# A change to a kernel

A Trainium2 kernel in Tile for eight cores. Each change is traced through the code before it is run; then its result is given, and at the end why.

## The inputs

From the reference program:

~~~python
D_MODEL = 1024
BATCH = 1
SEQ = 512
DEPTH = 1
N_META = 16
CHUNK = 128
PAD = CHUNK - N_META
RET_HEADS = 4
RET_DK = D_MODEL // RET_HEADS
RET_DV = 2 * RET_DK
SB_HEADS = D_MODEL // 64
SB_DH = 64
D_FF = -(-8 * D_MODEL // (3 * 256)) * 256
ROPE_BASE = 10000.0
NORM_EPS = 1e-6
GN_EPS = 1e-5
PROJ_SPLIT = (
    RET_HEADS * RET_DK,
    RET_HEADS * RET_DK,
    RET_HEADS * RET_DV,
    RET_HEADS * RET_DV,
    SB_HEADS * SB_DH,
    SB_HEADS * SB_DH,
    SB_HEADS * SB_DH,
    D_MODEL,
    D_MODEL,
)
PROJ_WIDTH = sum(PROJ_SPLIT)
kernel_name = "hybrid_retention_stickbreaking_block"
_drawn_inputs = setup_float32
def setup_float32(seed: int = 0) -> dict:
    key = jax.random.key(0)
    ks = jax.random.split(key, 12)
    f32 = jnp.float32
    nrm = lambda k, shape, fan: jax.random.normal(k, shape, f32) * (fan ** -0.5)
    gain = lambda k: 1.0 + 0.02 * jax.random.normal(k, (DEPTH, D_MODEL), f32)
    return {
        "x": jax.random.normal(ks[0], (BATCH, SEQ, D_MODEL), f32),
        "meta_tokens": jax.random.normal(ks[1], (N_META, D_MODEL), f32),
        "w_in": nrm(ks[2], (DEPTH, D_MODEL, PROJ_WIDTH), D_MODEL),
        "w_ret_out": nrm(ks[3], (DEPTH, RET_HEADS * RET_DV, D_MODEL), RET_HEADS * RET_DV),
        "w_sb_out": nrm(ks[4], (DEPTH, SB_HEADS * SB_DH, D_MODEL), SB_HEADS * SB_DH),
        "w_out": nrm(ks[5], (DEPTH, D_MODEL, D_MODEL), D_MODEL),
        "w_ffn_in": nrm(ks[6], (DEPTH, D_MODEL, 2 * D_FF), D_MODEL),
        "w_ffn_out": nrm(ks[7], (DEPTH, D_FF, D_MODEL), D_FF),
        "norm_mix_pre": gain(ks[8]),
        "norm_mix_post": gain(ks[9]),
        "norm_ffn_pre": gain(ks[10]),
        "norm_ffn_post": gain(ks[11]),
    }
def setup_float32(seed=0):
    import zlib
    import numpy as np
    out = dict(_drawn_inputs(seed))
    spreads = {}
    factors = {'norm_mix_post': 3.466, 'norm_ffn_pre': 3.518, 'norm_ffn_post': 4.904}
    for name, (base, spread) in spreads.items():
        noise = np.random.default_rng([zlib.crc32(name.encode()), seed]).standard_normal(out[name].shape)
        drawn = base * np.exp(spread * noise) if base else spread * noise
        out[name] = __import__('jax').numpy.asarray(drawn.astype(out[name].dtype))
    for name, factor in factors.items():
        out[name] = (out[name] * factor).astype(out[name].dtype)
    return out
def setup_inputs():
    return {k: jnp.asarray(v).astype(jnp.bfloat16) for k, v in setup_float32(0).items()}
~~~

## The kernel

This version passes the check below.

~~~python
import numpy as np
import ml_dtypes
from concourse import mybir, bass
from concourse.libnrt import PhysicalAddress, get_dma_mask_from_physical, logical_to_physical_core_id
AF = mybir.ActivationFunctionType
ALU = mybir.AluOpType
BF = mybir.dt.bfloat16
F32 = mybir.dt.float32
ALL = [list(range(8))]
NEG = -1.0e30
def input_shard_spec():
    return {}
def _tables():
    bf = ml_dtypes.bfloat16
    half = 128
    inv = 10000.0 ** (-np.arange(half, dtype=np.float64) / half)
    pos = np.concatenate([np.arange(512) + 16, np.arange(16)]).astype(np.float64)
    ang = inv[:, None] * pos[None, :]
    rot = np.concatenate([np.cos(ang), np.sin(ang)], axis=1)
    decay = np.zeros((4, 128, 1024))
    s = np.arange(128)[:, None].astype(np.float64)
    t = np.arange(512)[None, :].astype(np.float64)
    for h in range(4):
        lg = np.log1p(-(2.0 ** (-5.0 - h)))
        decay[h, :, :512] = np.where(t >= s, np.exp(lg * np.maximum(t - s, 0)), 0.0) / 16.0
        decay[h, :16, 512:] = np.exp(lg * (16 + t - s[:16])) / 16.0
    i = np.arange(128)
    ident = np.eye(128)
    tri = -(i[:, None] >= i[None, :]).astype(np.float64)
    ones = -np.ones((128, 128))
    mask = np.where(i[:, None] >= i[None, :], NEG, 0.0)
    quad = (i[:, None] % 32 == i[None, :] % 32).astype(np.float64)
    sel = np.zeros((128, 256))
    for a in range(2):
        for q in range(4):
            sel[4 * a + q, 128 * a + 32 * q:128 * a + 32 * q + 32] = 1.0
    pair = (i[:, None] % 64 == i[None, :] % 64).astype(np.float64)
    seg = lambda n: np.concatenate([np.full((n, 16), v) for v in (1, 0, 2, 0)], axis=1)
    trim = np.zeros((128, 64))
    trim[0:16, 0:16] = trim[32:48, 32:48] = tri[:16, :16]
    mats = np.concatenate([ident, tri, ones, mask, trim, -1.0 * (seg(128) == 1), -1.0 * (seg(128) == 2), np.zeros((128, 64)), pair, quad, sel], axis=1)
    return rot.astype(bf), decay.astype(bf), mats.astype(bf)
def kernel(tc, ins, outs):
    nc = tc.nc
    rot_np, decay_np, mats_np = _tables()
    rot_d = nc.inline_tensor(rot_np, name="rot_tab")
    decay_d = nc.inline_tensor(decay_np, name="decay_tab")
    mats_d = nc.inline_tensor(mats_np, name="mats_tab")
    pid = nc.sync.partition_id()
    head = pid // 2
    x, meta = ins["x"], ins["meta_tokens"]
    w_in = ins["w_in"]
    import contextlib
    with contextlib.ExitStack() as es:
        es.enter_context(tc.manual_schedule(engines={mybir.EngineType.PE, mybir.EngineType.Activation, mybir.EngineType.DVE, mybir.EngineType.Pool, mybir.EngineType.SP}))
        pool = es.enter_context(tc.sbuf_pool(name="sb", bufs=1))
        ps = es.enter_context(tc.psum_pool(name="ps", bufs=8))
        tags = {"scr": "kq", "xown": "xm", "th": "w_sq", "yc": "w_sk", "sgo": "w_sv", "kraw": "td", "sbr": "ysT", "gt": "td",
                "h2T": "wz", "xs": "t0", "xbuf": "t0", "h2allB": "t4", "w_qk": "t4", "w_fo1": "w_ro", "w_fo2": "w_so", "scr2": "hnT", "w_f": "spaT", "rallA": "t6", "rallB": "t7",
                "r1": "t6", "r2": "t7", "actA": "r3", "krc": "tb", "qrc": "tb", "krs": "tc", "qrs": "tc", "ysnd": "rot",
                "diag": "tb", "trawA": "skT", "trawB": "grawA", "rbA": "tc", "rbB": "qr"}
        def T(shape, dt, name):
            return pool.tile(shape, dt, name=name, tag=tags.get(name, name))
        def P(shape=(128, 512), dt=F32):
            return ps.tile(list(shape), dt, name="bank", tag="bank")
        load = nc.sync.dma_start
        def after(ld, other):
            tc.add_manual_dep(ld.ins, other.ins.name, mybir.DependencyInfo(mybir.DependencyClass.Sync, mybir.DependencyReason.DATA), reason="load after exchange")
        mats = T([128, 10, 128], BF, "mats")
        xs = T([128, 4, 1024], BF, "xs")
        load(out=xs[:, 0, :], in_=x[0, 0:128, :])
        nc.scalar.dma_start(out=mats[:, 0, :], in_=mats_d[:, 0:128])
        for c in range(1, 4):
            load(out=xs[:, c, :], in_=x[0, 128 * c:128 * (c + 1), :])
        xm = T([48, 1024], BF, "xm")
        nc.gpsimd.memset(xm[:], 0.0)
        nc.scalar.dma_start(out=xm[0:16, :], in_=meta[:, :])
        nc.scalar.dma_start(out=xm[32:48, :], in_=meta[:, :])
        ident, tri, nones, mask = (mats[:, i, :] for i in range(4))
        qsel = [mats[:8, 8 + a, :] for a in range(2)]
        trim = mats[:64, 4, 0:64]
        nonem = (mats[:, 4, 64:128], mats[:, 5, 0:64])
        gpre = T([128, 8], BF, "gpre")
        nc.scalar.dma_start(out=gpre[:], in_=ins["norm_mix_pre"][0, :].rearrange("(k p) -> p k", p=128))
        def wload(name, col0, n, mult):
            t = T([128, 8, n], BF, name)
            load(out=t[:], in_=w_in[0, :, bass.ds(mult * n + col0, n)].rearrange("(k p) c -> p k c", p=128))
            return t
        w_sq = T([128, 8, 128], BF, "w_sq")
        for a in range(2):
            load(out=w_sq[:, 4 * a:4 * a + 4, :], in_=w_in[0, 512 * a:512 * a + 512, bass.ds(pid * 128 + 6144, 128)].rearrange("(k p) c -> p k c", p=128))
        w_sk = wload("w_sk", 7168, 128, pid)
        load(out=mats[:, 1:10, :], in_=mats_d[:, 128:1280].rearrange("p (a b) -> p a b", a=9))
        w_sv = wload("w_sv", 8192, 128, pid)
        w_qk = T([128, 8, 256], BF, "w_qk")
        load(out=w_qk[:], in_=w_in[0, :, bass.ds((pid + 1) % 2 * 1024 + head * 256, 256)].rearrange("(k p) c -> p k c", p=128))
        rot = T([128, 2, 528], BF, "rot")
        load(out=rot[:], in_=rot_d[:, :].rearrange("p (a t) -> p a t", a=2))
        w_rv = wload("w_rv", 2048, 256, pid)
        dec = T([128, 2, 512], BF, "dec")
        load(out=dec[:], in_=decay_d[bass.ds(head, 1), :, :].rearrange("o p (a t) -> p (o a) t", a=2))
        w_rg = wload("w_rg", 4096, 256, pid)
        w_g = T([128, 8, 256], BF, "w_g")
        load(out=w_g[:], in_=w_in[0, :, bass.ds(pid % 2 * 1024 + pid // 2 * 256 + 9216, 256)].rearrange("(k p) c -> p k c", p=128))
        xown = T([64, 1024], BF, "xown")
        for a in range(2):
            load(out=xown[32 * a:32 * a + 32, :], in_=x[0, bass.ds(pid * 32 + 256 * a, 32), :])
        grow = T([8, 256], BF, "grow")
        load(out=grow[0:4, :], in_=ins["norm_mix_post"][0, :].rearrange("(q c) -> q c", q=4))
        load(out=grow[4:8, :], in_=ins["norm_ffn_post"][0, :].rearrange("(q c) -> q c", q=4))
        gffn = T([128, 8], BF, "gffn")
        load(out=gffn[:], in_=ins["norm_ffn_pre"][0, :].rearrange("(k p) -> p k", p=128))
        wz = T([128, 512], BF, "wz")
        nc.vector.memset(wz[:], 0.0)
        def warm(n):
            b = P()
            for i in range(n):
                nc.tensor.matmul(b[:], lhsT=wz[:, 0:128], rhs=wz[:], start=i == 0, stop=i == n - 1)
        warm(8)
        nhalf = T([128, 8], F32, "nhalf")
        nc.gpsimd.memset(nhalf[:], -0.5)
        hnT = T([128, 8, 560], BF, "hnT")
        junk = T([128, 1024], BF, "junk")
        junk2 = T([128, 1024], BF, "junk2")
        gpf = T([128, 8], F32, "gpf")
        nc.vector.tensor_copy(gpf[:], gpre[:])
        tiny = T([128, 1], F32, "tiny")
        nc.gpsimd.memset(tiny[:], 0.0)
        nc.scalar.activation(tiny[:], tiny[:], AF.Softplus)
        ssq = T([128, 5], F32, "ssq")
        nc.gpsimd.memset(ssq[:], 1.0)
        identf = T([128, 128], F32, "identf")
        pts = [P((128, 2, 512), BF) for _ in range(4)]
        ptm = P((128, 8, 48), BF)
        def square(eng, src, p, c):
            if eng == "a":
                nc.scalar.activation(junk[:p], src, AF.Square, accum_out=ssq[:p, c:c + 1])
            else:
                nc.vector.scalar_tensor_tensor(junk2[:p], src, 1.0, src, op0=ALU.mult, op1=ALU.mult, accum_out=ssq[:p, c:c + 1])
        for c in range(4):
            for k in range(8):
                nc.tensor.transpose(pts[k // 2][:, k % 2, 128 * c:128 * c + 128], xs[:, c, 128 * k:128 * k + 128], ident)
        for k in range(8):
            nc.tensor.transpose(ptm[:, k, :], xm[:, 128 * k:128 * k + 128], ident[:48, :48])
        square("a", xs[:, 0, :], 128, 0)
        square("d", xs[:, 1, :], 128, 1)
        square("a", xs[:, 2, :], 128, 2)
        for k in range(8):
            if k % 2 == 0:
                nc.scalar.activation(hnT[:, k, 0:512], pts[k // 2][:, k % 2, :], AF.Copy, scale=gpf[:, k:k + 1])
            else:
                nc.vector.tensor_scalar(hnT[:, k, 0:512], pts[k // 2][:, k % 2, :], gpf[:, k:k + 1], None, op0=ALU.mult)
        square("d", xs[:, 3, :], 128, 3)
        square("a", xm[:], 48, 4)
        nc.vector.tensor_tensor(hnT[:, :, 512:560], ptm[:], gpre[:].unsqueeze(2).to_broadcast([128, 8, 48]), op=ALU.mult)
        nc.gpsimd.tensor_copy(identf[:], ident)
        quadm = T([128, 128], F32, "quadm")
        nc.gpsimd.tensor_copy(quadm[:], mats[:, 7, :])
        ms5 = T([128, 5], F32, "ms5")
        rs5 = T([128, 5], F32, "rs5")
        rsq = T([128, 5], F32, "rsq")
        nc.vector.tensor_scalar(ms5[:], ssq[:], 1.0 / 1024, 1e-6, op0=ALU.mult, op1=ALU.add)
        nc.gpsimd.tensor_tensor(rs5[:], ms5[:], nhalf[:, 0:5], op=ALU.pow)
        def projT(w, lo, with_meta=False):
            b = P()
            for k in range(8):
                nc.tensor.matmul(b[:], lhsT=w[:, k, lo:lo + 128], rhs=hnT[:, k, 0:512], start=k == 0, stop=k == 7)
            m = None
            if with_meta:
                m = P((128, 16))
                for k in range(8):
                    nc.tensor.matmul(m[:], lhsT=w[:, k, lo:lo + 128], rhs=hnT[:, k, 512:528], start=k == 0, stop=k == 7)
            return b, m
        def vproj(w, n, mm):
            per = 512 // n
            out = []
            for g in range(4 // per):
                b = P((128, per, n))
                for i in range(per):
                    c = g * per + i
                    for k in range(8):
                        nc.tensor.matmul(b[:, i, :], lhsT=hnT[:, k, 128 * c:128 * c + 128], rhs=w[:, k, :], start=k == 0, stop=k == 7)
                out.append(b)
            m = P((mm, n))
            for k in range(8):
                nc.tensor.matmul(m[:], lhsT=hnT[:, k, 512:512 + mm], rhs=w[:, k, :], start=k == 0, stop=k == 7)
            return out, m
        def halfproj(w, a):
            b = P((128, 2, 256))
            for e in range(2):
                for k in range(8):
                    nc.tensor.matmul(b[:, e, :], lhsT=w[:, k, 128 * e:128 * e + 128], rhs=hnT[:, k, 256 * a:256 * a + 256], start=k == 0, stop=k == 7)
            return b
        sent = {}
        def exchange(cc, n, dst, src, **pattern):
            sent[n] = cc, cc.remote_dma_broadcast_einops(dst, src, remote_sem=cc.sems[int(n[1:])], **pattern), dst
            return cc.last_trigger
        def receive(*ns):
            for n in ns:
                cc, i, dst = sent[n]
                cc.wait_inc(cc.sems[int(n[1:])], i, acquire=[dst])
        A2A = dict(rearrange="R p e S f -> S p R e f")
        own2 = lambda t: t.rearrange("p e (s f) -> p e s f", s=8)
        ysall = T([128, 8, 2, 32], BF, "ysall")
        gall = [T([128, 8, 2, 32], BF, "gall" + n) for n in "AB"]
        yall = [T([128, 8, 2, 32], BF, "yall" + n) for n in "AB"]
        tall = [T([128, 8, 2, 32], BF, "tall" + n) for n in "AB"]
        kq = T([128, 2, 1056], BF, "kq")
        cm1 = tc.collective(replica_groups=ALL, shared_outs=[t[:] for t in [ysall, yall[0], tall[0], gall[0]]] + [kq[:, 1, :]], sems=5)
        cc1 = cm1.__enter__()
        bq, _ = projT(w_sq, 0)
        rsb = T([128, 512], F32, "rsb")
        br = P()
        bk, m = projT(w_sk, 0, True)
        (bv,), msv = vproj(w_sv, 128, 48)
        for c in range(4):
            nc.tensor.matmul(br[:, 128 * c:128 * c + 128], lhsT=rs5[:, c:c + 1].to_broadcast([128, 128]), rhs=identf[:], start=True, stop=True)
        brm = P((128, 16))
        nc.tensor.matmul(brm[:], lhsT=rs5[:16, 4:5].to_broadcast([16, 128]), rhs=identf[:16, :16], start=True, stop=True)
        nc.scalar.activation(rsb[:], br[:], AF.Copy)
        rsbm = T([128, 16], F32, "rsbm")
        nc.scalar.activation(rsbm[:], brm[:], AF.Copy)
        nc.vector.tensor_tensor(rsq[:], rs5[:], rs5[:], op=ALU.mult)
        sqT = T([128, 512], BF, "sqT")
        nc.vector.scalar_tensor_tensor(sqT[:], bq[:], 0.125, rsb[:], op0=ALU.mult, op1=ALU.mult)
        skT = T([128, 512], BF, "skT")
        nc.vector.tensor_tensor(skT[:], bk[:], rsb[:], op=ALU.mult)
        skm = T([128, 64], BF, "skm")
        nc.gpsimd.memset(skm[:], 0.0)
        for h in range(2):
            nc.vector.tensor_tensor(skm[64 * h:64 * h + 64, 32 * h:32 * h + 16], m[64 * h:64 * h + 64, :], rsbm[64 * h:64 * h + 64, :], op=ALU.mult)
        sv = T([128, 5, 128], BF, "sv")
        nc.gpsimd.memset(sv[:, 0, :], 0.0)
        for c in range(4):
            nc.vector.tensor_scalar(sv[:, 1 + c, :], bv[:, c, :], rs5[:, c:c + 1], None, op0=ALU.mult)
        for h in range(2):
            nc.vector.tensor_scalar(sv[32 * h:32 * h + 16, 0, 64 * h:64 * h + 64], msv[32 * h:32 * h + 16, 64 * h:64 * h + 64], rs5[32 * h:32 * h + 16, 4:5], None, op0=ALU.mult)
        kraw = T([128, 2, 528], BF, "kraw")
        for i in range(2):
            b, m = projT(w_qk, 128 * i, True)
            nc.scalar.activation(kraw[:, i, 0:512], b[:], AF.Copy)
            nc.vector.tensor_copy(kraw[:, i, 512:528], m[:])
        tcos = T([128, 2, 528], BF, "krc")
        tsin = T([128, 2, 528], BF, "krs")
        own = kq[:, 0, :].rearrange("p (a t) -> p a t", a=2)
        kr = T([128, 2, 640], BF, "kr")
        qr = T([128, 2, 512], BF, "qr")
        nc.gpsimd.memset(kr[:, :, 528:640], 0.0)
        nc.vector.tensor_tensor(tcos[:], kraw[:], rot[:, 0:1, :].to_broadcast([128, 2, 528]), op=ALU.mult)
        nc.vector.tensor_tensor(tsin[:], kraw[:], rot[:, 1:2, :].to_broadcast([128, 2, 528]), op=ALU.mult)
        nc.vector.tensor_tensor(own[:, 0, :], tcos[:, 0, :], tsin[:, 1, :], op=ALU.subtract)
        rotated = nc.vector.tensor_tensor(own[:, 1, :], tcos[:, 1, :], tsin[:, 0, :], op=ALU.add)
        def phys(arm, r):
            return logical_to_physical_core_id(arm.logical - arm.logical % 8 + r, arm.node_id_4, trn_type="TRN2")
        def send(cc, n, arm, r, src, dst):
            pd = phys(arm, r)
            mask = get_dma_mask_from_physical(arm.pa.phys, pd)
            pa = PhysicalAddress.from_phys(pd)
            cc.remote_dma_fused([bass.RemoteDMATransfer(dma_engine_mask=mask, src=bass.Src(src), dst=bass.Dst(dst, rid=pa.rid, pnc=pa.pnc, write_sem=cc.sems[n].sem))])
        def lanes(arm, r, to):
            return bin(get_dma_mask_from_physical(phys(arm, r), phys(arm, to))).count("1")
        for arm in tc.SwitchCoreId([mybir.EngineType.Pool]):
            me = arm.logical % 8
            send(cc1, 1, arm, me ^ 1, kq[:, 0, :], kq[:, 1, :])
            cc1.wait_inc(cc1.sems[1], lanes(arm, me ^ 1, me), acquire=[kq[:, 1, :]])
        w_ro = T([128, 16, 1024], BF, "w_ro")
        w_so = T([128, 8, 1024], BF, "w_so")
        w_o = T([128, 8, 1024], BF, "w_o")
        w_fo = [T([128, 8, 1024], BF, "w_fo0")]
        wf = ins["w_ffn_out"][0].rearrange("(r q) c -> q r c", q=352)
        def rows(t, src, k0, n=4):
            return load(out=t[:, k0:k0 + n, :], in_=src[0, 128 * k0:128 * (k0 + n), :].rearrange("(k p) c -> p k c", p=128))
        vpid = nc.vector.partition_id()
        def kq_select():
            nc.vector.tensor_copy(kr[:, :, 0:528], kq[:, bass.ds(vpid % 2, 1), :].rearrange("p o (a t) -> p (o a) t", a=2))
            nc.vector.tensor_copy(qr[:], kq[:, bass.ds((vpid + 1) % 2, 1), :].rearrange("p o (a t) -> p (o a) t", a=2)[:, :, 0:512])
        def q0(j):
            return max(j - 1, 0) * 128
        def nrow(j):
            return 16 if j == 0 else 128
        banks = [[(0, 1, 0)], [(1, 1, 0)], [(0, 2, 0), (0, 4, 384)], [(1, 2, 0), (1, 4, 384)], [(0, 3, 0)], [(1, 3, 0)]]
        where = {(h, j): (i, lo) for i, bk in enumerate(banks) for h, j, lo in bk}
        wide = [512, 512, 512, 512, 256, 256]
        spaT = T([128, 14, 512], BF, "spaT")
        sp, aT = spaT[:, 0:7, :], spaT[:, 7:14, :]
        def view(t, h, j, lo, hi):
            i, c = where[h, j]
            return t[:, i, c + lo - q0(j):c + hi - q0(j)]
        def zmm(group, tiles, final):
            todo = [(t, e) for t, i in zip(tiles, group) for e in banks[i]]
            todo.sort(key=lambda te: te[1][2])
            for t, (h, j, lo) in todo:
                n = 512 - q0(j)
                k0 = 128 * (j - 1)
                nc.tensor.matmul(t[:, lo:lo + n], lhsT=skT[64 * h:64 * h + 64, k0:k0 + 128], rhs=sqT[64 * h:64 * h + 64, q0(j):512], start=lo == 0, stop=False)
            for t, (h, j, lo) in todo:
                nc.tensor.matmul(t[:, lo:lo + 128], lhsT=ident, rhs=mask, start=False, stop=final and (lo > 0 or j != 2))
        def soft(group):
            tiles = [P() for _ in group]
            zmm(group, tiles, True)
            for t, i in zip(tiles, group):
                nc.scalar.activation(sp[:, i, 0:wide[i]], t[:, 0:wide[i]], AF.Softplus)
        def zmeta(stop):
            t = P()
            nc.tensor.matmul(t[:64, :], lhsT=skm[:], rhs=sqT[:], start=True, stop=stop)
            return t
        soft((0, 1, 2, 3, 4, 5))
        t = zmeta(True)
        nc.scalar.activation(sp[:64, 6, :], t[:64, :], AF.Softplus)
        nc.scalar.activation(tiny[:], tiny[:], AF.Exp)
        r3 = T([128, 2, 512], BF, "r3")
        r2 = T([128, 2, 512], BF, "r2")
        r1 = T([128, 2, 512], BF, "r1")
        for h in range(2):
            for dst, j, src in ((r3, 3, None), (r2, 2, r3), (r1, 1, r2)):
                a0, a1 = q0(j), q0(j) + 128
                nc.vector.tensor_copy(dst[:, h, a0:a1], view(sp, h, j, a0, a1))
                other = view(sp, h, 4, 384, 512) if src is None else src[:, h, a1:512]
                nc.vector.tensor_tensor(dst[:, h, a1:512], view(sp, h, j, a1, 512), other, op=ALU.add)
        def attn(group):
            tiles = [P() for _ in group]
            zmm(group, tiles, False)
            for t, i in zip(tiles, group):
                for h, j, lo in banks[i]:
                    n = 512 - q0(j)
                    nc.tensor.matmul(t[:, lo:lo + n], lhsT=tri, rhs=sp[:, i, lo:lo + n], start=False, stop=j == 4)
                    if j < 4:
                        src, t0 = {1: (r2, 128), 2: (r3, 256), 3: (None, 384)}[j]
                        rhs = view(sp, h, 4, 384, 512) if src is None else src[:, h, t0:512]
                        nc.tensor.matmul(t[:, lo + t0 - q0(j):lo + n], lhsT=nones, rhs=rhs, start=False, stop=j != 2)
                nc.scalar.activation(aT[:, i, 0:wide[i]], t[:, 0:wide[i]], AF.Exp)
        def attn_meta():
            t = zmeta(False)
            nc.tensor.matmul(t[:64, :], lhsT=trim, rhs=sp[:64, 6, :], start=False, stop=False)
            for h in range(2):
                nc.tensor.matmul(t[:64, :], lhsT=nonem[h], rhs=r1[:, h, :], start=False, stop=h == 1)
            nc.scalar.activation(aT[:64, 6, :], t[:64, :], AF.Exp)
        marks = {}
        xo = T([128, 2, 256], BF, "xo")
        gmf = T([128, 2, 256], BF, "gmf")
        gmp, gfp = gmf[:, 0, :], gmf[:, 1, :]
        sso = T([64, 1], F32, "sso")
        mso, rso, rsh, r2n = (T([128, 2], F32, n) for n in ("mso", "rso", "rsh", "r2n"))
        sso2 = T([64, 2], F32, "sso2")
        nc.gpsimd.memset(sso2[:], 0.0)
        csum = T([128, 2], F32, "csum")
        def own_norm():
            nc.vector.scalar_tensor_tensor(junk2[:64, :], xown[:], 1.0, xown[:], op0=ALU.mult, op1=ALU.mult, accum_out=sso[:])
            for a in range(2):
                nc.vector.tensor_copy(sso2[32 * a:32 * a + 32, a:a + 1], sso[32 * a:32 * a + 32])
            bo = P((128, 2))
            nc.tensor.matmul(bo[:], lhsT=quadm[:64, :], rhs=sso2[:], start=True, stop=True)
            nc.vector.tensor_scalar(csum[:], bo[:], 1024e-6, None, op0=ALU.add)
            nc.vector.tensor_scalar(mso[:], csum[:], 1.0 / 1024, None, op0=ALU.mult)
            nc.gpsimd.tensor_tensor(rso[:], mso[:], nhalf[:, 0:2], op=ALU.pow)
            nc.vector.tensor_scalar(rsh[:], rso[:], 0.5, None, op0=ALU.mult)
            nc.vector.scalar_tensor_tensor(r2n[:], rso[:], -1.0 / 512, rso[:], op0=ALU.mult, op1=ALU.mult)
        def own_rows():
            bx = P((128, 2, 256))
            for a in range(2):
                for q in range(4):
                    nc.tensor.matmul(bx[32 * q:32 * q + 32, a, :], lhsT=ident[:64, 32 * a:32 * a + 32], rhs=xown[:, 256 * q:256 * q + 256], start=True, stop=True, tile_position=(0, 32 * q))
            bgain = P((128, 2, 256))
            for a in range(2):
                nc.tensor.matmul(bgain[:, a, :], lhsT=qsel[a], rhs=grow[:], start=True, stop=True)
            nc.scalar.activation(xo[:], bx[:], AF.Copy)
            nc.scalar.activation(gmf[:], bgain[:], AF.Copy)
        rv = T([128, 5, 256], BF, "rv")
        nc.gpsimd.memset(rv[:, 0, :], 0.0)
        def rv_meta():
            m = P((16, 256))
            for k in range(8):
                nc.tensor.matmul(m[:], lhsT=hnT[:, k, 512:528], rhs=w_rv[:, k, :], start=k == 0, stop=k == 7)
            nc.scalar.activation(rv[:16, 0, :], m[:], AF.Copy)
        def rv_mm(b, c, ks=range(8)):
            for k in ks:
                nc.tensor.matmul(b[:, c % 2, :], lhsT=hnT[:, k, 128 * c:128 * c + 128], rhs=w_rv[:, k, :], start=k == 0, stop=k == 7)
        def rv_copy(a, b):
            nc.scalar.activation(rv[:, 1 + 2 * a:3 + 2 * a, :], b[:], AF.Copy)
        graw = [T([128, 2, 256], BF, "graw" + n) for n in "AB"]
        th = T([128, 2, 512], BF, "th")
        sgo = T([128, 2, 512], BF, "sgo")
        rsh_b = lambda a: rsb[:, 256 * a:256 * a + 256].unsqueeze(1).to_broadcast([128, 2, 256])
        def gate_send(a, b):
            marks['g', a] = nc.vector.tensor_tensor(graw[a][:], b[:], rsh_b(a), op=ALU.mult)
            return exchange(*((cc2, "b8") if a else (cc1, "a0")), gall[a][:], own2(graw[a][:]), **A2A)
        def gate_own(a):
            g = gall[a][:].rearrange("p r e f -> p (r e f)")
            nc.scalar.activation(th[:, a, :], g, AF.Tanh, scale=0.5)
            marks['go', a] = nc.vector.scalar_tensor_tensor(sgo[:, a, :], th[:, a, :], 1.0, g, op0=ALU.add, op1=ALU.mult)
        traw = [T([128, 2, 256], BF, "traw" + n) for n in "AB"]
        gt = T([128, 2, 256], F32, "gt")
        def merge_gate(a, b):
            nc.vector.tensor_tensor(gt[:], b[:], rsh_b(a), op=ALU.mult)
            marks["t", a] = nc.scalar.activation(traw[a][:], gt[:], AF.Tanh, scale=0.5)
            return exchange(*((cc2, "b7") if a else (cc1, "a2")), tall[a][:], own2(traw[a][:]), **A2A)
        sc = T([128, 5, 512], BF, "sc")
        parts = {0: [[(0, 0, 256), (1, 0, 256)], [(2, 128, 256)]],
                 1: [[(0, 256, 512), (1, 256, 512)], [(2, 256, 512), (3, 256, 512)], [(4, 384, 512)]]}
        ysnd = T([128, 2, 2, 256], BF, "ysnd")
        def scores_mm(a):
            for part in parts[a]:
                bank = P()
                lo = 0
                for j, t0, t1 in part:
                    k0 = 512 if j == 0 else 128 * (j - 1)
                    for i in range(2):
                        nc.tensor.matmul(bank[:, lo:lo + t1 - t0], lhsT=kr[:, i, k0:k0 + 128], rhs=qr[:, i, t0:t1], start=i == 0, stop=i == 1)
                    lo += t1 - t0
                yield part, bank
        def scores(a, banks):
            for part, bank in banks:
                lo = 0
                for j, t0, t1 in part:
                    n = t1 - t0
                    d = dec[:, 1, t0:t1] if j == 0 else dec[:, 0, t0 - q0(j):t1 - q0(j)]
                    marks['s', a] = nc.vector.scalar_tensor_tensor(sc[:, j, t0:t1], bank[:, lo:lo + n], rsq[:, (j + 4) % 5:(j + 4) % 5 + 1], d, op0=ALU.mult, op1=ALU.mult)
                    lo += n
        def ret_out(a):
            bank = P((128, 2, 256))
            js = [(j, t0, t1) for part in parts[a] for j, t0, t1 in part]
            for e in range(2):
                for j, t0, t1 in js:
                    nc.tensor.matmul(bank[:, e, t0 - 256 * a:t1 - 256 * a], lhsT=rv[:, j, 128 * e:128 * e + 128], rhs=sc[:, j, t0:t1], start=j == 0, stop=j == js[-1][0])
            marks['y', a] = nc.scalar.activation(ysnd[:, a], bank[:], AF.Copy)
            return exchange(*((cc2, "b6") if a else (cc1, "a3")), yall[a][:], own2(ysnd[:, a]), **A2A)
        yc = T([128, 2, 512], BF, "yc")
        uT = T([128, 2, 16, 32], BF, "uT")
        v4 = T([128, 2], F32, "v4")
        rs1 = T([128, 2], F32, "rs1")
        rsm = T([128, 2, 4], F32, "rsm")
        mask4 = T([128, 4], F32, "mask4")
        nc.vector.tensor_reduce(mask4[:], ident.rearrange("p (h f) -> p h f", h=4), op=ALU.add, axis=mybir.AxisListType.X)
        rs4 = T([128, 2, 4], F32, "rs4")
        diag = T([128, 2, 4, 128], BF, "diag")
        def mean(a):
            b = P((128, 4, 32))
            yv = yall[a][:].rearrange("p (h r) e f -> p h (r e) f", r=2)
            for i in range(4):
                nc.tensor.matmul(b[:], lhsT=nones, rhs=yv[:, :, i, :], start=i == 0, stop=i == 3)
            return b
        def center(a, b):
            yv = yall[a][:].rearrange("p (h r) e f -> p h (r e) f", r=2)
            sq = th[:, a, :].rearrange("p (i h f) -> p h i f", i=4, h=4)
            for h in range(4):
                y = yc[:, a, 128 * h:128 * h + 128].rearrange("p (i f) -> p i f", i=4)
                nc.vector.scalar_tensor_tensor(y, b[:, h:h + 1, :].to_broadcast([128, 4, 32]), 1.0 / 512, yv[:, h], op0=ALU.mult, op1=ALU.add)
                nc.scalar.activation(sq[:, h], y, AF.Square)
            nc.vector.tensor_tensor(uT[:, a].rearrange("p k f -> p (k f)"), yc[:, a, :], sgo[:, a, :], op=ALU.mult)
        def deviation(a):
            b = P((128, 1))
            for i in range(4):
                nc.tensor.matmul(b[:], lhsT=th[:, a, 128 * i:128 * i + 128], rhs=nones[:, 0:1], start=i == 0, stop=i == 3)
            nc.vector.tensor_scalar(v4[:, a:a + 1], b[:], r2n[:, a:a + 1], 1e-5, op0=ALU.mult, op1=ALU.add)
            nc.gpsimd.tensor_tensor(rs1[:, a:a + 1], v4[:, a:a + 1], nhalf[:, 0:1], op=ALU.pow)
        def diagonals(a):
            nc.vector.tensor_scalar(rsm[:, a, :], mask4[:], rs1[:, a:a + 1], rsh[:, a:a + 1], op0=ALU.mult, op1=ALU.mult)
            b = P((128, 4))
            nc.tensor.matmul(b[:], lhsT=quadm[:], rhs=rsm[:, a, :], start=True, stop=True)
            nc.vector.tensor_copy(rs4[:, a, :], b[:])
            for h in range(4):
                nc.vector.tensor_scalar(diag[:, a, h, :], ident, rs4[:, a, h:h + 1], None, op0=ALU.mult)
        def ro(a, between=None):
            rb = T([128, 4, 256], BF, "rb" + "AB"[a])
            for g in range(2):
                b = P((128, 2, 256))
                for k in range(8 * g, 8 * g + 8):
                    for q in range(4):
                        nc.tensor.matmul(b[32 * q:32 * q + 32, k // 4 % 2, :], lhsT=uT[:, a, k, :], rhs=w_ro[:, k, 256 * q:256 * q + 256],
                                         start=k % 4 == 0, stop=k % 4 == 3, tile_position=(0, 32 * q))
                if g == 0 and between:
                    between()
                marks['rb', a] = nc.scalar.activation(rb[:, 2 * g:2 * g + 2, :], b[:], AF.Copy)
            return rb
        sbr = T([128, 2, 256], BF, "sbr")
        def sb_out(a):
            b = P((128, 256))
            for k in range(8):
                for q in range(4):
                    nc.tensor.matmul(b[32 * q:32 * q + 32, :], lhsT=ysall[:, k, a, :], rhs=w_so[:, k, 256 * q:256 * q + 256], start=k == 0, stop=k == 7, tile_position=(0, 32 * q))
            nc.scalar.activation(sbr[:, a, :], b[:], AF.Copy)
        def gated(dst, gate, a, pt):
            for j in range(2):
                nc.vector.scalar_tensor_tensor(dst.rearrange("p (q j) t -> p j q t", j=2)[:, j], tall[a][:, gate:8:2, j, :], 1.0,
                                               pt[:, j, :].rearrange("p (q t) -> p q t", q=4), op0=ALU.add, op1=ALU.mult)
        def scr_k(i):
            return scr[:, i, :].rearrange("p (k t) -> p k t", t=32)
        def sb_T(a):
            pt = P((128, 2, 128), BF)
            for j in range(2):
                nc.tensor.transpose(pt[:, j, :], sbr[:, a, 128 * j:128 * j + 128], ident)
            return pt
        def ro_T(a, rb):
            pt = P((128, 2, 128))
            for j in range(2):
                for h in range(4):
                    nc.tensor.matmul(pt[:, j, :], lhsT=rb[:, h, 128 * j:128 * j + 128], rhs=diag[:, a, h, :], start=h == 0, stop=h == 3)
            return pt
        def merge(a, pr, pb):
            gated(scr_k(2 + a), 0, a, pr)
            gated(scr_k(a), 1, a, pb)
            nc.vector.tensor_tensor(scr_k(4 + a), scr_k(2 + a), scr_k(a), op=ALU.add)
            return scr_k(4 + a)
        def wo(mT):
            b = P((128, 256))
            for k in range(8):
                for q in range(4):
                    nc.tensor.matmul(b[32 * q:32 * q + 32, :], lhsT=mT[:, k, :], rhs=w_o[:, k, 256 * q:256 * q + 256], start=k == 0, stop=k == 7, tile_position=(0, 32 * q))
            return b
        class Half:
            def __init__(self, a):
                self.a, self.n = a, "AB"[a]
                self.st = T([128, 3], F32, "st" + self.n)
                self.tmp = T([128, 256], F32, "tmp" + self.n)
                self.h1 = T([128, 256], F32, "h1" + self.n)
                self.sm = [T([128, 1], F32, f"sm{i}{self.n}") for i in range(7)]
            def sums(self, b):
                nc.scalar.activation(junk[:, 0:256], b[:], AF.Square, accum_out=self.st[:, 0:1])
                nc.vector.tensor_tensor(self.tmp[:], b[:], gmp, op=ALU.mult)
                nc.scalar.activation(junk[:, 256:512], self.tmp[:], AF.Square, accum_out=self.st[:, 1:2])
                nc.vector.scalar_tensor_tensor(junk2[:, 0:256], self.tmp[:], 2.0, xo[:, self.a, :], op0=ALU.mult, op1=ALU.mult, accum_out=self.st[:, 2:3])
            def quad(self):
                self.q = P((128, 3))
                nc.tensor.matmul(self.q[:], lhsT=quadm[:], rhs=self.st[:], start=True, stop=True)
            def rstd(self):
                nc.vector.tensor_scalar(self.sm[0][:], self.q[:, 0:1], 1.0 / 1024, 4e-6, op0=ALU.mult, op1=ALU.add)
                nc.gpsimd.tensor_tensor(self.sm[1][:], self.sm[0][:], nhalf[:, 0:1], op=ALU.pow)
            def second(self):
                rs = self.sm[1][:, 0:1]
                nc.vector.tensor_copy(self.sm[6][:], self.q[:, 2:3])
                nc.vector.scalar_tensor_tensor(self.sm[2][:], self.q[:, 1:2], rs, self.sm[6][:], op0=ALU.mult, op1=ALU.add)
                nc.vector.scalar_tensor_tensor(self.sm[3][:], self.sm[2][:], rs, csum[:, self.a:self.a + 1], op0=ALU.mult, op1=ALU.add)
                nc.vector.tensor_scalar(self.sm[4][:], self.sm[3][:], 1.0 / 1024, 1e-6, op0=ALU.mult, op1=ALU.max)
                nc.gpsimd.tensor_tensor(self.sm[5][:], self.sm[4][:], nhalf[:, 0:1], op=ALU.pow)
                nc.vector.scalar_tensor_tensor(self.h1[:], self.tmp[:], rs, xo[:, self.a, :], op0=ALU.mult, op1=ALU.add)
            def normed(self):
                self.hn = scr[:, 6 + self.a, :]
                nc.vector.tensor_scalar(self.hn, self.h1[:], self.sm[5][:, 0:1], None, op0=ALU.mult)
            def spread(self):
                pt = P((128, 2, 128), BF)
                for j in range(2):
                    nc.tensor.transpose(pt[:, j, :], self.hn[:, 128 * j:128 * j + 128], ident)
                h2T = h2Ts[:, self.a, :].rearrange("p (k t) -> p k t", t=32)
                for j in range(2):
                    nc.vector.tensor_tensor(h2T.rearrange("p (q j) t -> p j q t", j=2)[:, j], pt[:, j, :].rearrange("p (q t) -> p q t", q=4),
                                            gffn[:].rearrange("p (q j) -> p j q", j=2)[:, j].unsqueeze(2).to_broadcast([128, 4, 32]), op=ALU.mult)
                return exchange(cc2, f"b{self.a}", h2all[self.a], h2T, repeat="R p k f -> S p R k f")
            def ffn_mm(self, b3, ws=(0, 1)):
                if b3 == 0 and ws[0] == 0:
                    self.act = T([128, 3, 256], BF, "act" + self.n)
                    self.tha, self.sa = scr2[:, 4 + 3 * self.a:7 + 3 * self.a, :], scr2[:, 10 + 3 * self.a:13 + 3 * self.a, :]
                    nc.gpsimd.memset(self.act[96:128, 2, :], 0.0)
                n = 128 if b3 < 2 else 96
                if ws[0] == 0:
                    self.bank = P((128, 2, 256))
                b = self.bank
                for i in ws:
                    w = (w_fa, w_fb)[i]
                    for k in range(8):
                        nc.tensor.matmul(b[:n, i, :], lhsT=w[:, k, 128 * b3:128 * b3 + n], rhs=h2all[self.a][:, :, k, :], start=k == 0, stop=k == 7)
            def ffn_act(self, b3):
                n, b = (128 if b3 < 2 else 96), self.bank
                nc.scalar.activation(self.tha[:n, b3, :], b[:n, 0, :], AF.Tanh, scale=0.5)
                nc.vector.scalar_tensor_tensor(self.sa[:n, b3, :], self.tha[:n, b3, :], 1.0, b[:n, 0, :], op0=ALU.add, op1=ALU.mult)
                nc.vector.tensor_tensor(self.act[:n, b3, :], self.sa[:n, b3, :], b[:n, 1, :], op=ALU.mult)
                av = self.act[:].rearrange("p b (s f) -> p b s f", s=8)
                if b3 == 1:
                    return exchange(cc2, f"b{2 + self.a}", aall[self.a][0], av[:, 0:2], rearrange="R p b S f -> S p R b f")
                if b3 == 2:
                    return exchange(cc2, f"b{9 + self.a}", aall[self.a][1], av[:, 2], rearrange="R p S f -> S p R f")
            def ffn_out(self, b3s):
                if 0 in b3s:
                    self.fo = P((128, 256))
                for b3 in b3s:
                    n = 128 if b3 < 2 else 96
                    for r in range(8):
                        for q in range(4):
                            nc.tensor.matmul(self.fo[32 * q:32 * q + 32, :], lhsT=(aall[self.a][0][:n, r, b3, :] if b3 < 2 else aall[self.a][1][:n, r, :]), rhs=w_fo[b3][:n, r, 256 * q:256 * q + 256],
                                             start=r == 0 and b3 == 0, stop=r == 7 and b3 == 2, tile_position=(0, 32 * q))
            def last_sums(self):
                nc.scalar.activation(junk[:, 0:256], self.fo[:], AF.Square, accum_out=self.st[:, 0:1])
                nc.vector.tensor_tensor(self.tmp[:], self.fo[:], gfp, op=ALU.mult)
            def last(self):
                self.q = P((128, 1))
                nc.tensor.matmul(self.q[:], lhsT=quadm[:], rhs=self.st[:, 0:1], start=True, stop=True)
                self.rstd()
                res = scr2[:, 2 + self.a, :]
                nc.vector.scalar_tensor_tensor(res, self.tmp[:], self.sm[1][:, 0:1], self.h1[:], op0=ALU.mult, op1=ALU.add)
                return exchange(cc2, f"b{4 + self.a}", rall[self.a], res, repeat="R p f -> S p R f")
            def store(self, other=None):
                ov = outs[0][0].rearrange("(a r t) (q c) -> a q t r c", a=2, t=32, q=4)[self.a]
                for q in range(4):
                    d = load(out=ov[q], in_=rall[self.a][32 * q:32 * q + 32, :, :])
                    if other is not None:
                        after(d, other)
        gA = gate_send(0, halfproj(w_rg, 0))
        wro = ins["w_ret_out"]
        rows(w_ro, wro, 0)
        rows(w_ro, wro, 4)
        after(rows(w_ro, wro, 8), rotated)
        after(rows(w_ro, wro, 12), marks['g', 0])
        rv_meta()
        b = P((128, 2, 256))
        rv_mm(b, 0)
        rv_mm(b, 1)
        rv_copy(0, b)
        kq_select()
        scores(0, list(scores_mm(0)))
        after(rows(w_so, ins["w_sb_out"], 0), marks['s', 0])
        attn((0, 1, 2, 3))
        yA = ret_out(0)
        after(rows(w_so, ins["w_sb_out"], 4), marks['y', 0])
        attn((4, 5))
        attn_meta()
        own_norm()
        scores(1, list(scores_mm(1)))
        own_rows()
        yb = P()
        nc.tensor.matmul(yb[:], lhsT=sv[:64, 0, :], rhs=aT[:64, 6, :], start=True, stop=False)
        for j in (1, 2, 3, 4):
            for h in range(2):
                nc.tensor.matmul(yb[64 * h:64 * h + 64, q0(j):512], lhsT=sv[:, j, 64 * h:64 * h + 64],
                                 rhs=view(aT, h, j, q0(j), 512), start=False, stop=j == 4)
        ysT = T([128, 2, 256], BF, "ysT")
        marks['ys'] = nc.vector.tensor_copy(ysT[:].rearrange("p a t -> p (a t)"), yb[:])
        ys_sent = exchange(cc1, "a4", ysall[:], own2(ysT[:]), **A2A)
        after(rows(w_o, ins["w_out"], 0), marks['ys'])
        receive("a0")
        gate_own(0)
        receive("a3")
        yc_bank = mean(0)
        b = halfproj(w_g, 0)
        center(0, yc_bank)
        tA = merge_gate(0, b)
        w_f = T([128, 2, 8, 352], BF, "w_f")
        w_fa, w_fb = w_f[:, 0], w_f[:, 1]
        wfl = lambda w, c: load(out=w, in_=ins["w_ffn_in"][0, :, bass.ds(pid * 352 + c, 352)].rearrange("(k p) c -> p k c", p=128))
        after(rows(w_o, ins["w_out"], 4), marks['t', 0])
        deviation(0)
        rbA = ro(0)
        after(wfl(w_fa, 0), marks['rb', 0])
        receive("a4", "a2")
        cm1.__exit__(None, None, None)
        sb_out(0)
        diagonals(0)
        scr = T([128, 8, 256], BF, "scr")
        prA = ro_T(0, rbA)
        pbA = sb_T(0)
        gb_ = halfproj(w_rg, 1)
        xbuf = T([128, 3584], BF, "xbuf")
        part = lambda lo, n, r: xbuf[:, lo:lo + n].rearrange(r, r=8, f=32)
        h2all = [part(0, 2048, "p (r k f) -> p r k f"), T([128, 8, 8, 32], BF, "h2allB")[:]]
        aall = [(part(2048 + 768 * a, 512, "p (r b f) -> p r b f"), part(2560 + 768 * a, 256, "p (r f) -> p r f")) for a in range(2)]
        rall = [T([128, 8, 256], BF, "rall" + n)[:] for n in "AB"]
        cm2 = tc.collective(replica_groups=ALL, shared_outs=h2all + [t for p in aall for t in p] + rall + [yall[1][:], tall[1][:], gall[1][:]], sems=11)
        cc2 = cm2.__enter__()
        mA = merge(0, prA, pbA)
        gB = gate_send(1, gb_)
        after(wfl(w_fb, 2816), marks['g', 1])
        after(load(out=w_fo[0][:, 0:2, :], in_=wf[0:128, 0:2, :]), marks['g', 1])
        wA = wo(mA)
        A, B = Half(0), Half(1)
        A.sums(wA)
        b = P((128, 2, 256))
        rv_mm(b, 2)
        rv_mm(b, 3, range(3))
        A.quad()
        rv_mm(b, 3, range(3, 8))
        rv_copy(1, b)
        A.rstd()
        A.second()
        receive("b8")
        yB = ret_out(1)
        A.normed()
        h2Ts = T([128, 2, 256], BF, "h2T")
        hA = A.spread()
        gate_own(1)
        after(load(out=w_fo[0][:, 2:5, :], in_=wf[0:128, 2:5, :]), hA)
        b = halfproj(w_g, 1)
        receive("b6")
        yc_bank = mean(1)
        sb_out(1)
        center(1, yc_bank)
        rbB = ro(1, lambda: deviation(1))
        tB = merge_gate(1, b)
        after(load(out=w_fo[0][:, 5:8, :], in_=wf[0:128, 5:8, :]), marks['rb', 1])
        diagonals(1)
        scr2 = T([128, 16, 256], BF, "scr2")
        receive("b0")
        A.ffn_mm(0)
        pbB = sb_T(1)
        prB = ro_T(1, rbB)
        A.ffn_act(0)
        receive("b7")
        mB = merge(1, prB, pbB)
        A.ffn_mm(1, (0,))
        wB = wo(mB)
        A.ffn_mm(1, (1,))
        B.sums(wB)
        aA = A.ffn_act(1)
        A.ffn_mm(2, (0,))
        B.quad()
        B.rstd()
        A.ffn_mm(2, (1,))
        B.second()
        B.normed()
        A.ffn_act(2)
        hB = B.spread()
        w_fo.append(T([128, 8, 1024], BF, "w_fo1"))
        w_fo.append(T([128, 8, 1024], BF, "w_fo2"))
        wfo = lambda i, r0, n, k: load(out=w_fo[i][:n, k:k + 4], in_=wf[r0:r0 + n, k:k + 4])
        wfo(1, 128, 128, 0)
        after(wfo(1, 128, 128, 4), aA)
        after(wfo(2, 256, 96, 0), hB)
        wfo(2, 256, 96, 4)
        receive("b2")
        A.ffn_out(range(2))
        receive("b1")
        for b3 in range(3):
            B.ffn_mm(b3)
            B.ffn_act(b3)
        receive("b9")
        A.ffn_out((2,))
        A.last_sums()
        receive("b3")
        B.ffn_out(range(2))
        A.last()
        receive("b10")
        B.ffn_out((2,))
        B.last_sums()
        B.last()
        receive("b4", "b5")
        cm2.__exit__(None, None, None)
        A.store()
        B.store()
~~~

## The check

Each version is built for the chip and then run in the instruction-level simulator with its race detector on. The run must end, and the outputs must be finite and agree with the reference within bounds. A version can fail by a data race, a semaphore race, a deadlock, NaN or inf, wrong values, a read of memory that it has not written, or a refusal by the build. The simulator fills memory that was never written with NaN and refuses most reads of bytes that still belong to an earlier tile. Tile gives a tile its slot at its first write; tiles of one tag take their slots in the order in which the code first writes them, while other ready work may be reordered; a deadlock over slots is found when the kernel is built.

## Change 1, to the kernel above

~~~diff
--- before.py
+++ after.py
@@ -185,9 +185,9 @@
             for k in range(8):
                 nc.tensor.matmul(m[:], lhsT=hnT[:, k, 512:512 + mm], rhs=w[:, k, :], start=k == 0, stop=k == 7)
             return out, m
-        def halfproj(w, a):
-            b = P((128, 2, 256))
-            for e in range(2):
+        def halfproj(w, a, es=(0, 1), b=None):
+            b = P((128, 2, 256)) if b is None else b
+            for e in es:
                 for k in range(8):
                     nc.tensor.matmul(b[:, e, :], lhsT=w[:, k, 128 * e:128 * e + 128], rhs=hnT[:, k, 256 * a:256 * a + 256], start=k == 0, stop=k == 7)
             return b
@@ -545,18 +545,19 @@
                     nc.vector.tensor_tensor(h2T.rearrange("p (q j) t -> p j q t", j=2)[:, j], pt[:, j, :].rearrange("p (q t) -> p q t", q=4),
                                             gffn[:].rearrange("p (q j) -> p j q", j=2)[:, j].unsqueeze(2).to_broadcast([128, 4, 32]), op=ALU.mult)
                 return exchange(cc2, f"b{self.a}", h2all[self.a], h2T, repeat="R p k f -> S p R k f")
-            def ffn_mm(self, b3, ws=(0, 1)):
-                if b3 == 0 and ws[0] == 0:
+            def ffn_mm(self, b3, ws=(0, 1), ks=range(8)):
+                first = ws[0] == 0 and ks[0] == 0
+                if b3 == 0 and first:
                     self.act = T([128, 3, 256], BF, "act" + self.n)
                     self.tha, self.sa = scr2[:, 4 + 3 * self.a:7 + 3 * self.a, :], scr2[:, 10 + 3 * self.a:13 + 3 * self.a, :]
                     nc.gpsimd.memset(self.act[96:128, 2, :], 0.0)
                 n = 128 if b3 < 2 else 96
-                if ws[0] == 0:
+                if first:
                     self.bank = P((128, 2, 256))
                 b = self.bank
                 for i in ws:
                     w = (w_fa, w_fb)[i]
-                    for k in range(8):
+                    for k in ks:
                         nc.tensor.matmul(b[:n, i, :], lhsT=w[:, k, 128 * b3:128 * b3 + n], rhs=h2all[self.a][:, :, k, :], start=k == 0, stop=k == 7)
             def ffn_act(self, b3):
                 n, b = (128 if b3 < 2 else 96), self.bank
@@ -584,9 +585,14 @@
                 self.q = P((128, 1))
                 nc.tensor.matmul(self.q[:], lhsT=quadm[:], rhs=self.st[:, 0:1], start=True, stop=True)
                 self.rstd()
-                res = scr2[:, 2 + self.a, :]
-                nc.vector.scalar_tensor_tensor(res, self.tmp[:], self.sm[1][:, 0:1], self.h1[:], op0=ALU.mult, op1=ALU.add)
-                return exchange(cc2, f"b{4 + self.a}", rall[self.a], res, repeat="R p f -> S p R f")
+                own = rall[self.a]
+                nc.vector.scalar_tensor_tensor(own[:, 0, :], self.tmp[:], self.sm[1][:, 0:1], self.h1[:], op0=ALU.mult, op1=ALU.add)
+                for arm in tc.SwitchCoreId([mybir.EngineType.Pool]):
+                    me = arm.logical % 8
+                    if me:
+                        send(cc2, 4 + self.a, arm, 0, own[:, 0, :], own[:, me, :])
+                    else:
+                        cc2.wait_inc(cc2.sems[4 + self.a], sum(lanes(arm, r, 0) for r in range(1, 8)), acquire=[own[:, 1:8, :]])
             def store(self, other=None):
                 ov = outs[0][0].rearrange("(a r t) (q c) -> a q t r c", a=2, t=32, q=4)[self.a]
                 for q in range(4):
@@ -646,21 +652,24 @@
         scr = T([128, 8, 256], BF, "scr")
         prA = ro_T(0, rbA)
         pbA = sb_T(0)
-        gb_ = halfproj(w_rg, 1)
+        gb_ = halfproj(w_rg, 1, (0,))
         xbuf = T([128, 3584], BF, "xbuf")
         part = lambda lo, n, r: xbuf[:, lo:lo + n].rearrange(r, r=8, f=32)
         h2all = [part(0, 2048, "p (r k f) -> p r k f"), T([128, 8, 8, 32], BF, "h2allB")[:]]
         aall = [(part(2048 + 768 * a, 512, "p (r b f) -> p r b f"), part(2560 + 768 * a, 256, "p (r f) -> p r f")) for a in range(2)]
         rall = [T([128, 8, 256], BF, "rall" + n)[:] for n in "AB"]
+        for t in rall:
+            nc.gpsimd.memset(t[:, 1:8, :], 0.0)
         cm2 = tc.collective(replica_groups=ALL, shared_outs=h2all + [t for p in aall for t in p] + rall + [yall[1][:], tall[1][:], gall[1][:]], sems=11)
         cc2 = cm2.__enter__()
         mA = merge(0, prA, pbA)
+        wA = wo(mA)
+        halfproj(w_rg, 1, (1,), gb_)
+        A, B = Half(0), Half(1)
+        A.sums(wA)
         gB = gate_send(1, gb_)
         after(wfl(w_fb, 2816), marks['g', 1])
         after(load(out=w_fo[0][:, 0:2, :], in_=wf[0:128, 0:2, :]), marks['g', 1])
-        wA = wo(mA)
-        A, B = Half(0), Half(1)
-        A.sums(wA)
         b = P((128, 2, 256))
         rv_mm(b, 2)
         rv_mm(b, 3, range(3))
@@ -681,36 +690,39 @@
         yc_bank = mean(1)
         sb_out(1)
         center(1, yc_bank)
+        tB = merge_gate(1, b)
         rbB = ro(1, lambda: deviation(1))
-        tB = merge_gate(1, b)
         after(load(out=w_fo[0][:, 5:8, :], in_=wf[0:128, 5:8, :]), marks['rb', 1])
         diagonals(1)
         scr2 = T([128, 16, 256], BF, "scr2")
         receive("b0")
-        A.ffn_mm(0)
+        A.ffn_mm(0, (0,))
         pbB = sb_T(1)
         prB = ro_T(1, rbB)
-        A.ffn_act(0)
+        A.ffn_mm(0, (1,))
         receive("b7")
         mB = merge(1, prB, pbB)
+        A.ffn_act(0)
         A.ffn_mm(1, (0,))
         wB = wo(mB)
+        B.sums(wB)
         A.ffn_mm(1, (1,))
-        B.sums(wB)
+        A.ffn_mm(2, (0,), range(2))
+        B.quad()
+        A.ffn_mm(2, (0,), range(2, 8))
+        B.rstd()
         aA = A.ffn_act(1)
-        A.ffn_mm(2, (0,))
-        B.quad()
-        B.rstd()
         A.ffn_mm(2, (1,))
         B.second()
         B.normed()
+        hB = B.spread()
         A.ffn_act(2)
-        hB = B.spread()
         w_fo.append(T([128, 8, 1024], BF, "w_fo1"))
         w_fo.append(T([128, 8, 1024], BF, "w_fo2"))
-        wfo = lambda i, r0, n, k: load(out=w_fo[i][:n, k:k + 4], in_=wf[r0:r0 + n, k:k + 4])
+        wfo = lambda i, r0, n, k, m=4: load(out=w_fo[i][:n, k:k + m], in_=wf[r0:r0 + n, k:k + m])
         wfo(1, 128, 128, 0)
-        after(wfo(1, 128, 128, 4), aA)
+        wfo(1, 128, 128, 4, 2)
+        after(wfo(1, 128, 128, 6, 2), aA)
         after(wfo(2, 256, 96, 0), hB)
         wfo(2, 256, 96, 4)
         receive("b2")
@@ -729,7 +741,6 @@
         B.ffn_out((2,))
         B.last_sums()
         B.last()
-        receive("b4", "b5")
         cm2.__exit__(None, None, None)
         A.store()
         B.store()
~~~

### Trace

1. Hunks in order.
 - `halfproj` gains `es` and `b`, so one bank can be filled in two calls.
 - `ffn_mm` gains `ks`; `self.bank` is allocated when `first` is true.
 - `last` writes `own[:, 0, :]`, sends to core 0 on sems 4 and 5, and core 0 waits inside the switch.
 - The `w_rg` projection splits around `wo(mA)`; `rall` slots 1..7 get Pool memsets before `cm2`; `A.sums` moves before `gate_send(1, gb_)`.
 - `merge_gate(1, b)` moves before `ro(1, ...)`.
 - The A/B FFN section is reordered: `ffn_mm(0)` is split, `ffn_act(0)` moves after `merge`, `B.sums` moves up, `ffn_mm(2, (0,), ...)` moves before `ffn_act(1)`, and `B.spread` moves before `ffn_act(2)`.
 - The `w_fo1` load of rows k=4..7 becomes two loads of 2.
 - `receive("b4", "b5")` is removed.

2. `halfproj` split. `gb_ = halfproj(w_rg, 1, (0,))` writes columns 0..255 of one bank with start at k=0 and stop at k=7. Then `wo(mA)` writes a different bank. `halfproj(w_rg, 1, (1,), gb_)` starts at k=0 in columns 256..511. Does the second start damage the first half? The Trainium skill's PSUM page says `first_mm` clears bits over the bank and quadrants, not data, and group e=0 is already complete. The data remains, and `gate_send` reads after both calls. Live banks here are prA, pbA, gb_ and wA, 4 of 8. Closed.

3. `rall` memset. rallA is 8·256·2 = 4096 bytes on tag `t6`, shared with `r1`; rallB is on `t7`, shared with `r2`. The last readers of r1 and r2 are the matmuls in `attn_meta` and `attn`, far earlier. GpSimd writes SBUF, which is legal. Could a peer's write to slot me on core 0 meet the memset? The memset is written before `cm2.__enter__()`, which lists `rall` in `shared_outs`, and the peer's data leaves only after `b0`, `b2` and `b9`, each needing core 0's own cc2 sends. No overlap is visible.

4. `last` by hand. Core 3, Half A: DVE writes `own[:, 0, :]`, then sends it to core 0 at `own[:, 3, :]` with `sems[4]`. Core 7 goes to slot 7. Core 0 keeps slot 0 and waits for `sum(lanes(arm, r, 0) for r in range(1, 8))`. The sender's mask is `get_dma_mask_from_physical(arm.pa.phys, pd)`, the same pair as `lanes(arm, r, 0)`, so the count agrees with the senders. Half B uses sem 5. Index 10 is the highest of 11. Can core 0's wait on A hold back something a peer needs for A? Peers need b9 and b3 before their `A.last`, and core 0 triggered both earlier. No cycle.

5. `store` on cores 1..7 reads slot 0 (own rows) and zeros in slots 1..7, so their output copies lack the other cores' rows. Whether the check reads those copies is not in the printed lines. On core 0 the `acquire` covers `own[:, 1:8, :]`, in place of the removed receive. This stays open but weighs little beside an earlier fault, if one exists.

6. `merge_gate(1, b)` before `ro`. `b` is still `halfproj(w_g, 1)`, since `mean`, `sb_out` and `center` use local names. `gt` is one tile, written again after its first tanh. `trawB` is on tag `grawA`, whose sender was a0. `th[:, 1]` squares are written in `center` before `deviation` reads them. Closed.

7. FFN, b3=0. `A.ffn_mm(0, (0,))`: `first` is true, so `act`, `tha`, `sa` and bank X0 are made; X0[:, 0, :] gets k=0..7. `A.ffn_mm(0, (1,))`: `ws[0]` is 1, so `first` is false and `self.bank` stays X0; X0[:, 1, :] is filled. `A.ffn_act(0)` precedes any new allocation, so it reads X0 with both halves full, and the half-0 data survives the second start as in step 2. Closed.

8. FFN, b3=1. `A.ffn_mm(1, (0,))` sets `self.bank = P((128, 2, 256))`, X1. `wo(mB)` and `B.sums(wB)` use wB's bank. `A.ffn_mm(1, (1,))` fills X1[:, 1, :]. X1 is complete but unread.

9. FFN, b3=2. `A.ffn_mm(2, (0,), range(2))`: `first = ws[0] == 0 and ks[0] == 0` is true, so `self.bank` becomes a new tile X2. It writes `b[:n, 0, :]` with n=96, k=0 and 1. `range(2, 8)` has `ks[0]` = 2, so `first` is false and X2[:96, 0, :] completes. Splitting k is sound: `B.quad` uses another bank between.

10. Which bank does `aA = A.ffn_act(1)` read? Its first line is `n, b = (128 if b3 < 2 else 96), self.bank`. With b3=1, n is 128, and `self.bank` is now X2, since nothing saved X1. The old order called `ffn_act(1)` before `ffn_mm(2, (0,))`; the new one calls it after.

11. Following that read. `nc.scalar.activation(self.tha[:n, b3, :], b[:n, 0, :], AF.Tanh, scale=0.5)` reads X2[0:128, 0, :]. Only partitions 0..95 were written by X2's matmuls, so partitions 96..127 hold an earlier bank tile's bytes or nothing. Next, `b[:n, 1, :]` is read on all 128 partitions, while its writer `A.ffn_mm(2, (1,))` is written after `ffn_act(1)`. Both reads touch bytes no instruction has written under X2. Tile orders a read after earlier traced writes; here there is none to wait for. The fault holds on every core and schedule.

12. Remaining places. `B.spread()` before `A.ffn_act(2)` uses `h2Ts[:, 1]`, its own half; the `w_fo1` loads cover k = 0..3, 4..5 and 6..7, all eight. B's loop calls `ffn_mm(b3)` then `ffn_act(b3)`, so its bank is right.

13. Weighing. The certain fault is step 11: the first bad access is the Tanh over X2 partitions 96..127, ahead of the stores in step 5. Even without that refusal, block 1 of A's activations would be computed from block 2's gate, giving wrong values, but the unwritten read is met earlier. Forecast: a read of PSUM bytes that this tile never wrote.

Verdict before the run: it reads memory that it has not written, or goes out of bounds (chance of passing: 3 in 100).

### Result

The version read memory that it had not written, or went out of bounds.

~~~text
concourse.bass_interp.WorkerFailure: Worker process crashed during simulation: 1 (exit code 1), 5 (exit code 1), 7 (exit code 1)
Worker 1 raised RuntimeError: Attempt to read data for psum tensor bank_2251 (id: 72) accessed memory that's potentially conflicting with
- bank_2071 (line 65, id: 63)
(The other workers' errors are in this exception's `raised`, and on stderr.)
~~~

## Trying a fix

Step 11 found this fault: worker 1's refused read of bank_2251 (id 72) is likely the Tanh reading partitions 96..127 of X2, where bytes of the earlier bank_2071 (id 63) remain. Each block needs its own handle, so the new order can stay.

~~~diff
--- before.py
+++ after.py
@@ -511,4 +511,5 @@
             def __init__(self, a):
                 self.a, self.n = a, "AB"[a]
+                self.banks = {}
                 self.st = T([128, 3], F32, "st" + self.n)
                 self.tmp = T([128, 256], F32, "tmp" + self.n)
@@ -554,6 +555,6 @@
                 n = 128 if b3 < 2 else 96
                 if first:
-                    self.bank = P((128, 2, 256))
-                b = self.bank
+                    self.banks[b3] = P((128, 2, 256))
+                b = self.banks[b3]
                 for i in ws:
                     w = (w_fa, w_fb)[i]
@@ -561,5 +562,5 @@
                         nc.tensor.matmul(b[:n, i, :], lhsT=w[:, k, 128 * b3:128 * b3 + n], rhs=h2all[self.a][:, :, k, :], start=k == 0, stop=k == 7)
             def ffn_act(self, b3):
-                n, b = (128 if b3 < 2 else 96), self.bank
+                n, b = (128 if b3 < 2 else 96), self.banks[b3]
                 nc.scalar.activation(self.tha[:n, b3, :], b[:n, 0, :], AF.Tanh, scale=0.5)
                 nc.vector.scalar_tensor_tensor(self.sa[:n, b3, :], self.tha[:n, b3, :], 1.0, b[:n, 0, :], op0=ALU.add, op1=ALU.mult)
~~~

ffn_act(1) now reads X1, whose two halves are filled on 128 partitions, and ffn_act(2) reads X2 on 96. X1 lives longer, beside wB, X2 and the bank of B.quad: four of eight, so no slot deadlock is expected. The first fault may have hidden another: the hand-written sends to core 0, their counts, and the zero rows that cores 1 to 7 store. That is the main remaining risk. Chance of passing: 80 in 100.

The patched version passed the check.

The run confirms the separate block banks, with the changed order and the new sends to core 0 kept; the patched version was not run on a chip. It cures the fault: `ffn_act(1)` reads block 1's own bank. It takes back nothing of the change and adds no wait; block 1's bank only stays in use longer. The try's "four of eight" counts one bank too many: `B.sums` has read wB before `B.quad` can write its own bank, so of those four at most three are needed at once. Moving `A.ffn_act(1)` back before `A.ffn_mm(2, (0,), range(2))` should also mend it, but gives up that part of the new order; it was not run.

## Why change 1 failed

The rule that refuses the read comes from the check's text: the simulator refuses most reads of bytes that still belong to an earlier tile. One attribute, `self.bank`, serves three blocks. Before the change each `ffn_act(b3)` was written before the next call of `ffn_mm` that rebinds it, so the name still meant that block's bank.

A chip would be harmed (not run): block 1's activations would come from block 2's product and leftovers. The Trainium skill's PSUM page says unwritten bytes keep old data that VectorE and ScalarE can read.

The trace in hindsight. The forecast before the first run was right. Step 10 decided it, with the partition count of step 11.

Step 2, "Live banks here are prA, pbA, gb_ and wA": `wo(mA)` needs `merge` to have read prA and pbA, so of these four only gb_ and wA are needed once wA is written.

Step 4, "core 0's wait on A": `cc2.wait_inc` only declares the count and holds no engine. Later uses of `own[:, 1:8, :]` wait.

Step 7, "precedes any new allocation": `sb_T(1)` and `ro_T(1, rbB)` allocate pbB and prB in between. What holds is that `self.bank` is not rebound.

Step 5's doubt is settled as far as this check goes: the patched version keeps those stores and the new sends, and passes.

To carry over. When a change moves a consumer past the next call of a helper that rebinds an attribute such as `self.bank`, check which tile the attribute names at the moment of the read, and whether that tile has been written over the whole range read.
